# A change to a kernel

A Trainium2 kernel in raw Bass. Each change is traced through the code before it is run; then its result is given, and at the end why.

## The inputs

From the reference program:

~~~python
D_MODEL = 1024
BATCH = 1
SEQ = 256
DEPTH = 1
HEAD_DIM = 64
DSA_HEADS = 16
DSA_KV_DIM = 64
IDX_HEADS = 8
IDX_DIM = 32
DSA_TOPK = 256
NSA_HEADS = 16
NSA_KV_HEADS = 2
NSA_GROUP = NSA_HEADS // NSA_KV_HEADS
CMP_BLOCK = 32
CMP_STRIDE = 16
SEL_BLOCK = 64
SEL_TOPN = 4
WINDOW = 512
SSD_INNER = 2 * D_MODEL
SSD_HEAD_DIM = 64
SSD_HEADS = SSD_INNER // SSD_HEAD_DIM
SSD_GROUPS = 4
SSD_HPG = SSD_HEADS // SSD_GROUPS
SSD_STATE = 128
SSD_CONV_DIM = SSD_INNER + 2 * SSD_GROUPS * SSD_STATE
CONV_WIDTH = 4
SSD_CHUNK = 128
D_FF = 4 * D_MODEL
Q_BLOCK = 128
EPS = 1e-6
NEG = -1e30
IN_SPLITS = (DSA_HEADS * HEAD_DIM, DSA_KV_DIM, DSA_KV_DIM, IDX_HEADS * IDX_DIM, IDX_DIM, IDX_HEADS,
             NSA_HEADS * HEAD_DIM, 6 * NSA_KV_HEADS * HEAD_DIM, 3 * NSA_HEADS,
             SSD_INNER, SSD_CONV_DIM, SSD_HEADS, 3 * D_MODEL)
D_IN = sum(IN_SPLITS)
DEPTH_2 = 2
EPS_RMS = 1e-6
EPS_LN = 1e-5
W_CONV = D_MODEL
CONV_K = 31
W_POOL = D_MODEL
POOL_WINDOWS = (2, 4, 8, 16)
def setup_inputs(seed=0):
    out = dict(first_inputs(seed))
    for name, value in second_inputs(seed + 1).items():
        if name != "x":
            out[name + "_2"] = value
    return out
def setup_inputs(seed=0):
    import zlib
    import numpy as np
    out = dict(_drawn_inputs(seed))
    spreads = {}
    factors = {'dsa_q_norm': 8.0,
     'dsa_k_norm': 8.0,
     'nsa_q_norm': 8.0,
     'nsa_k_norm': 8.0,
     'nsa_cmp_pos': 8.0,
     'ssd_conv_b': 3.809,
     'ssd_d': 6.833,
     'ssd_norm_g': 5.202,
     'norm2_g': 3.207,
     'norm_even_2': 7.798,
     'conv_a_b_2': 61.642,
     'ln_a_g_2': 64.0,
     'ln_a_b_2': 64.0,
     'pool_b_2': 31.372,
     'pool_scale_2': 2.826,
     'norm_odd_2': 39.04,
     'conv_c_b_2': 36.08,
     'b_rg_2': 195.674,
     'b_ig_2': 64.0,
     'final_norm_2': 23.088}
    for name, (base, spread) in spreads.items():
        noise = np.random.default_rng([zlib.crc32(name.encode()), seed]).standard_normal(out[name].shape)
        drawn = base * np.exp(spread * noise) if base else spread * noise
        out[name] = jnp.asarray(drawn.astype(out[name].dtype))
    for name, factor in factors.items():
        out[name] = (out[name] * factor).astype(out[name].dtype)
    return out
~~~

## The kernel

This version passes the check below. Parts that the changes do not touch are left out, as marked.

~~~python
from contextlib import ExitStack
import concourse.bass as bass
from concourse import mybir
F32 = mybir.dt.float32
F32R = mybir.dt.float32r
ALU = mybir.AluOpType
ACT = mybir.ActivationFunctionType
AX = mybir.AxisListType
P = 128
S = 256
NT = S // P
D = 1024
KD = D // P
HD = 64
NEG = -1e30
MARK = -3e38
TOPK = 64
SCALE = HD ** -0.5
N_CMP = 15
SSD_H = 32
FFC = 4 * D // P
LRU_H = 12
CONV_K = 31
WINDOWS = (2, 4, 8, 16)
RING = 5
HIS = 3
AHEAD = 2
TOK = 408
TOK_IW, TOK_NG, TOK_DT, TOK_DV, TOK_VS, TOK_VW = 0, 8, 56, 88, 152, 280
COLUMNS = [("norm1", 8), ("dq_g", 1), ("dk_g", 1), ("nq_g", 1), ("nk_g", 3), ("cmp_pos", 64),
           ("ssd_cw", 96), ("ssd_cb", 24), ("ssd_d", 16), ("ssd_g", 16), ("norm2", 8),
           ("even_g", 8), ("even_cw", 248), ("even_cb", 8), ("ln_g", 8), ("ln_b", 8), ("pool_b", 8),
           ("pool_s", 8), ("odd_g", 8), ("odd_cw", 48), ("odd_cb", 12), ("b_rg", 12), ("b_ig", 12),
           ("lam", 12), ("final_g", 8)]
AT, _n = {}, 0
for _name, _w in COLUMNS:
    AT[_name] = _n
    _n += _w
NCOLS = _n
PHASES = [("iq", 2, 8), ("ik", 1, 8), ("dk", 1, 8), ("kc", 1, 8), ("vc", 1, 8), ("ks", 1, 8), ("kw", 1, 8),
          ("dq", 8, 8), ("nq", 8, 8), ("xbc", 24, 8), ("sz", 16, 8), ("mg", 24, 8),
          ("br_dsa", 8, 8), ("br_nsa", 8, 8), ("br_ssd", 8, 16), ("w_out", 8, 8),
          ("ff1", 32, 8), ("ff2", 8, 32), ("val_glu", 16, 8), ("b_val", 8, 8), ("b_gate", 8, 8),
          ("a_gate", 8, 8), ("pool", 8, 2), ("even_yb", 8, 8), ("even_ya", 8, 8), ("xr", 12, 8), ("gate", 12, 8),
          ("rg_ig", 24, 1), ("odd_out", 8, 12)]
ON_VECTOR = {"br_dsa", "br_nsa", "br_ssd", "w_out", "ff2", "even_yb", "even_ya", "odd_out"}
PLAIN = {"br_dsa", "br_nsa", "b_val", "pool", "rg_ig"}
XT, HH, HL, DQ, NQ, SZ, XB, MGA, MGB, XD = 0, 8, 16, 24, 32, 40, 56, 80, 88, 96
KCP, DK, KC, VC, KS, KW = 40, 44, 45, 46, 47, 48
WTOK, HF0 = 56, 69
WCMP = 80
RL, IDX = 96, 100
IQ, IKZ = 112, 114
XW, HST = 112, 116
HF = 116
FFH, FFL, FFR, FFS = 24, 56, 88, 92
UB, VA, TA, AC, GA, GB, BV, DP, YA, YB, YAL, YBL, SQ = 24, 33, 41, 49, 57, 65, 73, 82, 90, 98, 106, 33, 114
XC, U2, TI, GG, LA, R2, W1, LYH, LYL = 24, 36, 48, 60, 72, 84, 96, 36, 72
ARENA = 124
def schedule():
    out = []
    jobs = {name: [("job", name, i) for i in range(n)] for name, n, _ in PHASES}
    def squared(q, projections):
        for c, job in enumerate(projections):
            out.extend([job, ("nsq", q, c)])
            if c >= 1:
                out.append(("nsum", q, c - 1))
        out.extend([("nsum", q, 7), ("norm", q)])
    out += [("nsq", 0, c) for c in range(8)] + [("nsum", 0, c) for c in range(8)] + [("norm", 0)] + [("split", "h0", c) for c in range(8)] + [("fills",), ("tok", 0), ("tok", 1)]
    for name in ("iq", "ik", "dk", "kc", "vc", "ks", "kw"):
        out += jobs[name]
    out += [("cmp_in",), ("cmp_mm",)]
    out += [("qsq", 0), ("qsq", 1), ("qap", 0), ("qsq", 2), ("qap", 1), ("qsq", 3), ("qap", 2), ("qap", 3)]
    for n, job in enumerate(jobs["dq"] + jobs["nq"]):
        out.append(job)
        if n >= 1:
# ... lines 77 to 106 left out
    at = 0
# ... lines 108 to 135 left out
    pool, a_gate, even_yb = jobs["pool"], jobs["a_gate"], jobs["even_yb"]
    val_glu, b_val = jobs["val_glu"], jobs["b_val"]
# ... lines 138 to 160 left out
    xr, rg_ig = jobs["xr"], jobs["rg_ig"]
# ... lines 162 to 170 left out
    for j in range(12):
        out.append(jobs["gate"][j])
        if j < 3:
            out += [("lru", 6 + 2 * j), ("lru", 7 + 2 * j)]
# ... lines 175 to 180 left out
        if j >= 4:
            out.append(("scanout", j - 4))
    for h in range(9, 12):
        out += [("scan", h), ("scanout", h - 1)]
    out += [("scanout", 11)] + [("split", "ly", c) for c in range(12)]
    squared(4, jobs["odd_out"])
    out.append(("store",))
    at, splits = 0, {}
    order = [s for s in out if s[0] == "job"]
    starts = []
    for s in order:
        starts += [s] * {name: k for name, _, k in PHASES}[s[1]]
    units = len(starts) // 8
    for u in range(units):
        if starts[8 * u][1] not in PLAIN:
            splits.setdefault(("tok", 0) if u < AHEAD else starts[8 * (u - AHEAD)], []).append(("wsplit", u))
    final = []
    for s in out:
        final += splits.get(s, []) + [s]
    out = final
    assert len(set(out)) == len(out)
    return out
def psum_tenants(steps):
    turns = {"proj": [], "score": [], "turn": [], "pv": [], "mean": []}
    where = {}
    def add(group, key, readers):
        where[key] = (group, len(turns[group]))
        turns[group].append(readers)
    for s in steps:
        k = s[0]
        if k == "job":
            add("proj", s, "D" if s[1] in ON_VECTOR else "A")
        elif k in ("tok", "cmp_mm", "idx", "cbt", "st"):
            add("score", s, "A")
        elif k in ("sA", "pA"):
# ... lines 216 to 221 left out
        elif k in ("vcmp", "pT", "sB", "btr"):
# ... lines 223 to 229 left out
        elif k in ("norm", "qsq", "acum", "ynorm"):
# ... lines 231 to 236 left out
def program(nc, x_t, w_stream, w_tok, w_cmp, cols, rows, out):
# ... lines 238 to 241 left out
    at = 0
# ... lines 243 to 257 left out
    with ExitStack() as ctx:
        def sb(name, shape):
            return ctx.enter_context(nc.sbuf_tensor(name, shape, F32))
        def psum(name, shape):
            return ctx.enter_context(nc.psum_tensor(name, shape, F32))
        sems = {}
        def sem(name):
            if name not in sems:
                sems[name] = ctx.enter_context(nc.semaphore(name))
            return sems[name]
        def under(name, shape, back):
            return nc.alloc_sbuf_tensor_at(name, shape, F32R, offset=nc.sbuf_base - back)
        arena = sb("arena", [P, ARENA, S])
        arena_r = [under(f"arena_r{c}", [P, 4, S], (ARENA - c) * S * 4) for c in range(0, ARENA, 4)]
        ring = sb("ring", [P, RING, 8, P])
        ring_lo = under("ring_lo", [P, RING, 8, P], RING * 8 * P * 4)
        ring_hi = ctx.enter_context(nc.sbuf_tensor("ring_hi", [P, HIS, 8, P], F32R))
        par = sb("par", [P, NCOLS])
        row = sb("row", [P, 2 * SSD_H])
        tok = sb("tok", [P, NT, TOK])
        sbuf_s = sb("sbuf_s", [P, 4, 512])
        sbuf_t = sb("sbuf_t", [P, 2, 512])
        raw = sb("raw", [P, 3, 3 + S])
        th = sb("th", [P, 3, S])
        sqb = sb("sqb", [P, 2, S])
        root = sb("root", [P, 2, S])
        rinv = sb("rinv", [P, S])
        kk_d = sb("kk_d", [P, 2, S])
        kk_s = sb("kk_s", [P, 2, 2, S])
        kk_w = sb("kk_w", [P, 2, 2, S])
        kk_c = sb("kk_c", [P, 2, 2, 32])
        kcr = sb("kcr", [P, 2, 2, 32])
        vcl = sb("vcl", [P, 4, P])
        pc = arena[:, RL:RL + 2, :].rearrange("p c s -> p (c s)").rearrange("p (h n) -> p h n", n=32)
        ec = arena[:, RL + 2, :].rearrange("p (h n) -> p h n", n=16)
        rq = sb("rq", [P, 64])
        pct = arena[:, IQ:IQ + 4, :].rearrange("p (t c) s -> p t (c s)", t=NT)
        bmt = kk_d[:, :, :].rearrange("p a s -> p (a s)").rearrange("p (g n) -> p g n", g=4)
        cbt = kk_s[:, :, :, :].rearrange("p t a s -> p t (a s)")
        caus = sb("caus", [P, NT, S])
        jneg = sb("jneg", [P, P])
        dmask = arena[:, IDX + 2:IDX + 4, :]
        ident = sb("ident", [P, P])
        ones = sb("ones", [P, P])
        mean_d = sb("mean_d", [P, P])
        mean_h = sb("mean_h", [P, P])
        upper = sb("upper", [P, P])
        cneg = sb("cneg", [P, NT, 16])
        cvis = sb("cvis", [P, NT, 16])
        icnt = sb("icnt", [P, 4, 16])
        small = sb("small", [P, 64])
        gates = sb("gates", [P, NT, 48])
        sp = sb("sp", [P, 6, 76])
        dta = sb("dta", [P, 64])
        ea = sb("ea", [P, 32])
        ac = sb("ac", [P, 96])
        dec = sb("dec", [P, 32])
        half = sb("half", [P, 160])
        m8 = sb("m8", [P, 8])
        srow = sb("srow", [P, 4, 8])
        crow = row[:, 0:48].rearrange("p (r h) -> p r h", r=3)
        ytmp = pct[:, 0, 0:2 * P].rearrange("p (c i) -> p c i", c=2)
        wtmp = kk_w[:, :, :, :].rearrange("p a b s -> p a (b s)")[:, :, 0:272]
        bank = {"proj": [psum(f"p_proj{i}", [P, 512]) for i in range(3)],
                "score": [psum(f"p_score{i}", [P, 512]) for i in range(2)],
                "turn": [psum("p_turn", [P, 512])]}
        bank["pv"] = [psum("p_pv", [P, 512])]
        bank["mean"] = [psum("p_mean", [P, 512])]
        filled = {g: sem(f"{g}_filled") for g in turns}
        read = {(g, e): sem(f"{g}_read_{'act' if e == 'A' else 'dve'}") for g in turns for e in "AD"}
        w_in = [sem(f"w_in{i}") for i in range(RING)]
        def A(c, n=1):
            return arena[:, c, :] if n == 1 else arena[:, c:c + n, :]
        def R(c):
            return arena_r[c // 4][:, c % 4, :]
        def flat(c, n):
            return arena[:, c:c + n, :].rearrange("p c s -> p (c s)")
        wtok = flat(WTOK, 13)[:, 0:8 * TOK].rearrange("p (k n) -> p k n", k=8)
        wcmp = flat(WCMP, 8).rearrange("p (v m e) -> p v m e", v=2, m=16)
# ... lines 337 to 342 left out
        def col(name, i=0):
            return par[:, AT[name] + i:AT[name] + i + 1]
        def slot(key):
            g, n = where[key]
            return bank[g][n % slots[g]][:, 0:256 if g == "mean" else 512]
        def turn(key):
            return where[key][1]
        def readers_done(eng, key):
            g, n = where[key]
            prev = n - slots[g]
            if prev >= 0:
                for e in turns[g][prev]:
                    eng.wait_ge(read[g, e], sum(e in r for r in turns[g][:prev + 1]))
        def was_read(eng, key, reader="A"):
            g, n = where[key]
            eng.wait_ge(read[g, reader], sum(reader in r for r in turns[g][:n + 1]))
        parts = {"y": (lambda c: A(SZ + c), lambda c: R(XB + c), lambda c: R(XD + c), "yf_ready", "P"),
                 "mix": (lambda c: A(MGA + c), lambda c: R(HH + c), lambda c: R(HL + c), "mixf_ready", "P"),
                 "ff": (lambda c: A(FFS + c % 4), lambda c: R(FFH + c), lambda c: R(FFL + c), "ffs_ready", "D"),
                 "ya": (lambda c: A(SQ + c), lambda c: R(YA + c), lambda c: R(YAL + c), "yaf_ready", "P"),
                 "yb": (lambda c: A(GB + c), lambda c: R(YB + c), lambda c: R(YBL + c), "ybf_ready", "P"),
                 "ly": (lambda c: A(GG + c), lambda c: R(LYH + c), lambda c: R(LYL + c), "lyf_ready", "P")}
        for q in range(4):
            src = HF0 if q == 0 else HF
            parts[f"h{q}"] = (lambda c, src=src: A(src + c), lambda c: R(HH + c), lambda c: R(HL + c),
                              "hf_ready", "P")
        def source_count(tag, c):
            return c + 1 + (8 * int(tag[1]) if tag[0] == "h" else 0)
        split_units = [s[1] for s in steps if s[0] == "wsplit"]
        hi_slot = {u: n % HIS for n, u in enumerate(split_units)}
        hi_before = {u: split_units[n - HIS] if n >= HIS else None for n, u in enumerate(split_units)}
        hi_turn = {u: n + 1 for n, u in enumerate(split_units)}
        unit_of = {}
        for s in order:
            for b in range(first[s], first[s] + blocks[s]):
                unit_of.setdefault(b // 8, s[1])
        def on_gpsimd(u):
            if unit_of[u] in ("val_glu", "b_gate", "a_gate", "even_yb", "xr", "gate"):
                return True
            if unit_of[u] in ("xbc",):
                return hi_turn[u] % 3 > 0
            return hi_turn[u] % 2 == 0
        lo_turn = {}
        for side in (True, False):
            for n, u in enumerate([u for u in split_units if on_gpsimd(u) == side]):
                lo_turn[u] = n + 1
        def remainder(eng, u):
            eng.wait_ge(sem("w_hi_ready"), hi_turn[u])
            return eng.tensor_tensor(ring_lo[:, u % RING, :, :].rearrange("p k n -> p (k n)"),
                                     ring[:, u % RING, :, :].rearrange("p k n -> p (k n)"),
                                     ring_hi[:, hi_slot[u], :, :].rearrange("p k n -> p (k n)").bitcast(F32),
                                     ALU.subtract)
        def part_remainder(eng, tag, c):
            src, hi, lo, _, _ = parts[tag]
            eng.wait_ge(sem(f"hi_{tag}"), c + 1)
            return eng.tensor_tensor(lo(c), src(c), hi(c).bitcast(F32), ALU.subtract)
        qn = [(A(DK), S, 52), (A(KS), S, 54), (A(KW), S, 55),
              (kcr[:, 0, :, :].rearrange("p g n -> p (g n)"), 64, 53)]
        def soft(i):
            if i < 16:
                return i // 8, i % 8, kk_d[:, :, :], DQ, dmask, TOK_DV, None
            u, kind = (i - 16) // 2, (i - 16) % 2
            t, c = u // 8, u % 8
            g = c // 4
            kk = (kk_w if kind else kk_s)[:, g, :, :]
            return t, c, kk, NQ, caus, (TOK_VW if kind else TOK_VS) + 64 * g, kind + 1
        CONSTS, ZEROS = 6 + 4 * 16, 22
        SMALL_ZEROS = 14
        block = ctx.enter_context(nc.Block())
        @block.sync
        def _(sp_eng):
            sp_eng.dma_start(arena[:, XT:XT + 8, :], x_t).then_inc(sem("x_in"), 16)
            sp_eng.dma_start(par[:, :], cols).then_inc(sem("par_in"), 16)
            sp_eng.dma_start(wtok, w_tok).then_inc(sem("wtok_in"), 16)
            for u in range(n_units):
                if u >= RING:
                    sp_eng.wait_ge(filled["proj"], used[u - RING])
                sp_eng.dma_start(ring[:, u % RING, :, :].rearrange("p k n -> p (k n)"),
                                 w_stream[u]).then_inc(w_in[u % RING], 16)
            sp_eng.wait_ge(sem("hf_ready"), 40)
            sp_eng.dma_start(out, arena[:, HF:HF + 8, :]).then_inc(sem("stored"), 16)
            sp_eng.wait_ge(sem("stored"), 16)
        @block.gpsimd
        def _(pool):
            consts = sem("consts")
            counts, last = {}, []
            def note(semaphore):
                n = str(semaphore.name)
                counts[n] = counts.get(n, 0) + 1
                last[:] = [semaphore, counts[n]]
            def settle():
                if last:
                    pool.wait_ge(*last)
            def link(ins):
                ins.then_inc(sem("pool_chain"), 1)
                note(sem("pool_chain"))
                settle()
            n = [0]
            def const(ins):
                ins.then_inc(consts, 1)
                note(consts)
                n[0] += 1
# ... lines 445 to 462 left out
            for s in steps:
# ... lines 464 to 484 left out
                elif k == "uE":
# ... lines 486 to 490 left out
                    if t == 1:
                        e = sbuf_t[:, i % 2, :].rearrange("p (h i) -> p h i", h=4)
                        link(pool.tensor_tensor(e, e, A(XB + 20 + g)[:, P:S].unsqueeze(1).to_broadcast([P, 4, P]),
                                                ALU.mult))
                    if i == 0:
                        was_read(pool, ("cbt", 1))
                    pool.tensor_tensor(
                        l, l, cbt[:, t, P * g:P * g + P].unsqueeze(1).to_broadcast([P, 4, P]),
                        ALU.mult).then_inc(sem("m_ready"), 1); note(sem("m_ready"))
                elif k == "job" and s[1] == "mg":
                    j = s[2]
                    was_read(pool, s)
                    gate = A((MGA if j < 8 else MGB) + j % 8)
                    pool.tensor_scalar(gate, gate, 0.5, 0.5, ALU.mult, ALU.add)\
                        .then_inc(sem("mg_ready"), 1); note(sem("mg_ready"))
                elif k == "wsplit" and on_gpsimd(s[1]):
                    remainder(pool, s[1]).then_inc(sem("w_lo_pool"), 1); note(sem("w_lo_pool"))
                elif k == "split" and parts[s[1]][4] == "P":
                    part_remainder(pool, s[1], s[2]).then_inc(sem(f"lo_{s[1]}"), 1)
                    note(sem(f"lo_{s[1]}"))
                elif k == "pads":
                    was_read(pool, ("job", "ff2", 7), "D")
                    pool.memset(ub[:, :, 0:30], 0.0).then_inc(sem("pads_ready"), 1); note(sem("pads_ready"))
                    pool.memset(bv[:, :, 0:16], 0.0).then_inc(sem("pads_ready"), 1); note(sem("pads_ready"))
                elif k == "winsum":
                    c = s[1]
                    g, w = c // 2, WINDOWS[c // 2]
                    was_read(pool, ("job", "b_val", c))
                    if c == 0:
                        pool.wait_ge(sem("pads_ready"), 2)
                    src, reach, flip = bv[:, c, :], 1, 0
                    while reach < w:
                        dst = wtmp[:, flip, :]
                        lo = 2 * reach - 1
                        link(pool.tensor_tensor(dst[:, lo:272], src[:, lo:272], src[:, lo - reach:272 - reach],
# ... lines 526 to 532 left out
        def _(act):
# ... lines 534 to 536 left out
            def note(semaphore):
                n = str(semaphore.name)
                counts[n] = counts.get(n, 0) + 1
                last[:] = [semaphore, counts[n]]
            def settle():
                if last:
                    act.wait_ge(*last)
            def link(ins):
                ins.then_inc(sem("act_chain"), 1)
                note(sem("act_chain"))
                settle()
            def take(key):
                act.wait_ge(filled[where[key][0]], turn(key) + 1)
                return slot(key)
            act.wait_ge(sem("zeros"), SMALL_ZEROS)
            ths = [0]
            for s in steps:
# ... lines 554 to 557 left out
                elif k == "tok":
                    ps = take(s)
                    act.activation(tok[:, s[1], :], ps[:, 0:TOK], ACT.Copy).then_inc(read["score", "A"], 1); note(read["score", "A"])
                elif k == "softplus":
                    act.wait_ge(read["score", "A"], 2)
# ... lines 563 to 566 left out
                    act.wait_ge(sem("abs_ready"), 1)
                    act.activation(sp[:, 1, :], sp[:, 1, :], ACT.Exp, scale=-1.0).then_inc(sem("expabs_ready"), 1); note(sem("expabs_ready"))
                elif k == "acum":
                    ps = take(s)
                    act.activation(ac[:, :], ps[:, 0:96], ACT.Copy).then_inc(read["mean", "A"], 1); note(read["mean", "A"])
                    act.wait_ge(sem("decarg_ready"), 1)
                    act.activation(dec[:, :], dec[:, :], ACT.Exp).then_inc(sem("dec_ready"), 1); note(sem("dec_ready"))
# ... lines 574 to 613 left out
                elif k == "pT":
                    act.activation(pct[:, s[1], :], take(s), ACT.Copy).then_inc(read["turn", "A"], 1)
                elif k == "sE":
                    i = s[1]
# ... lines 618 to 625 left out
                elif k == "sB":
# ... lines 627 to 629 left out
                    if i >= 2:
                        act.wait_ge(sem("pv_done"), i - 1)
                    act.activation(sbuf_t[:, i % 2, 0:256 * (t + 1)], ps[:, 0:256 * (t + 1)], ACT.Copy)\
                        .then_inc(read["turn", "A"], 1); note(read["turn", "A"])
                elif k == "sC" and s in where:
                    i = s[1]
                    t, c, _, q, _, _, _ = soft(i)
                    act.wait_ge(sem("pv_done"), i + 1)
                    act.activation(A(q + c)[:, P * t:P * t + P], slot(s)[:, 0:P], ACT.Copy)\
                        .then_inc(read["pv", "A"], 1); note(read["pv", "A"])
# ... lines 640 to 649 left out
                elif k == "cbt":
                    ps = take(s)
                    act.activation(cbt[:, s[1], :], ps, ACT.Copy).then_inc(read["score", "A"], 1); note(read["score", "A"])
                elif k == "st":
                    g = s[1]
                    ps = take(s)
                    act.activation(hst[:, 512 * g:512 * g + 512], ps, ACT.Copy).then_inc(read["score", "A"], 1); note(read["score", "A"])
                elif k == "uE":
                    i = s[1]
                    if i >= 8:
                        key = ("uA", i)
                        ps = take(key)
                        was_read(act, key, "D")
                        if i == 8:
                            act.wait_ge(sem("pv_done"), 48)
                        elif i >= 10:
                            act.wait_ge(sem("pv_done"), 48 + i - 1)
                        act.activation(sbuf_t[:, i % 2, :], ps, ACT.Exp).then_inc(read["score", "A"], 1)
                        note(read["score", "A"])
                    act.wait_ge(sem("seg_ready"), i + 1)
                    l = sbuf_s[:, i % 4, :]
                    act.activation(l, l, ACT.Exp).then_inc(sem("l_ready"), 1); note(sem("l_ready"))
                elif k == "wsplit":
                    u = s[1]
                    act.wait_ge(w_in[u % RING], 16 * (u // RING + 1))
                    if hi_before[u] is not None:
                        act.wait_ge(filled["proj"], used[hi_before[u]])
                    act.activation(ring_hi[:, hi_slot[u], :, :].rearrange("p k n -> p (k n)"),
                                   ring[:, u % RING, :, :].rearrange("p k n -> p (k n)"), ACT.Copy)\
                        .then_inc(sem("w_hi_ready"), 1); note(sem("w_hi_ready"))
                elif k == "split":
                    _, tag, c = s
                    src, hi, lo, ready, _ = parts[tag]
                    act.wait_ge(sem(ready), source_count(tag, c))
                    act.activation(hi(c), src(c), ACT.Copy).then_inc(sem(f"hi_{tag}"), 1)
                    note(sem(f"hi_{tag}"))
                elif k == "ynorm":
                    ps = take(s)
                    act.activation(root[:, 0, :], ps, ACT.Sqrt, bias=small[:, 0:1], scale=0.5).then_inc(read["mean", "A"], 1); note(read["mean", "A"])
                elif k == "ln":
                    ps = take(s)
                    act.activation(root[:, 1, :], ps, ACT.Copy).then_inc(read["mean", "A"], 1); note(read["mean", "A"])
                elif k == "lnv":
                    ps = take(s)
                    act.activation(root[:, 0, :], ps, ACT.Sqrt, bias=small[:, 1:2]).then_inc(read["mean", "A"], 1); note(read["mean", "A"])
                elif k == "lnout":
                    c = s[1]
                    act.wait_ge(sem("ln_z"), c + 1)
                    link(act.activation(A(AC + c), A(AC + c), ACT.Identity, bias=half[:, 8 + c:9 + c],
                                        scale=half[:, c:c + 1]))
                    act.activation(A(SQ + c), A(AC + c), ACT.Tanh).then_inc(sem("ln_tanh"), 1); note(sem("ln_tanh"))
                elif k == "lru":
# ... lines 702 to 710 left out
                elif k == "job" and s[1] not in ON_VECTOR:
# ... lines 712 to 715 left out
                    if name == "pool":
                        act.activation(A(HF + j), ps, ACT.Identity, bias=half[:, 56 + j:57 + j],
                                       scale=col("pool_s", j)).then_inc(done, 1); note(done)
                    elif name == "iq":
                        act.activation(A(IQ + j), ps, ACT.Copy).then_inc(done, 1); note(done)
                    elif name == "ik":
                        act.wait_ge(sem("zeros"), ZEROS)
# ... lines 723 to 725 left out
                    elif name in ("dk", "kc", "vc", "ks", "kw"):
                        to = {"dk": DK, "kc": KC, "vc": VC, "ks": KS, "kw": KW}[name]
                        act.activation(A(to), ps, ACT.Copy).then_inc(done, 1); note(done)
                    elif name in ("dq", "nq"):
                        n = j if name == "dq" else 8 + j
# ... lines 731 to 742 left out
                    elif name == "mg":
                        if j >= 16:
                            was_read(act, ("job", "br_nsa", j - 16), "D")
                        act.activation(A((MGA if j < 8 else MGB) + j % 8), ps, ACT.Tanh, scale=0.5).then_inc(done, 1); note(done)
                    elif name == "ff1":
                        if j >= 4:
                            act.wait_ge(sem("ffs_ready"), j - 3)
                        act.activation(A(FFR + j % 4), ps, ACT.Relu).then_inc(done, 1); note(done)
                    elif name == "val_glu":
                        c = j // 2
                        if j % 2 == 0:
                            act.activation(A(VA + c), ps, ACT.Copy, scale=0.5).then_inc(done, 1); note(done)
                        else:
                            act.activation(A(TA + c), ps, ACT.Tanh, scale=0.5).then_inc(done, 1); note(done)
                    elif name == "b_val":
                        if j == 0:
                            act.wait_ge(sem("pads_ready"), 2)
                        act.activation(A(DP + j), ps, ACT.Copy)
                        act.activation(bv[:, j, 16:16 + S], ps, ACT.Copy, scale=1.0 / WINDOWS[j // 2]).then_inc(done, 1); note(done)
                    elif name in ("sz", "a_gate", "b_gate", "gate"):
                        to = {"sz": SZ, "a_gate": GA, "b_gate": GB, "gate": GG}[name]
# ... lines 764 to 770 left out
                        if b >= 3:
                            act.wait_ge(sem("gated"), b - 2)
                        act.activation(th[:, b % 3, :], ps, ACT.Tanh, scale=0.5).then_inc(done, 1); note(done)
                    elif name == "rg_ig":
                        h = j // 2
                        if j % 2 == 0:
                            link(act.activation(A(U2 + h), ps, ACT.Tanh, bias=half[:, 16 + h:17 + h], scale=0.5))
                            act.activation(A(U2 + h), A(U2 + h), ACT.Tanh, bias=half[:, 40 + h:41 + h],
                                           scale=half[:, 40 + h:41 + h]).then_inc(done, 1); note(done)
                        else:
                            act.activation(A(TI + h), ps, ACT.Tanh, bias=half[:, 28 + h:29 + h], scale=0.5)\
                                .then_inc(done, 1); note(done)
        @block.vector
        def _(dve):
            counts, last = {}, []
            def note(semaphore):
                n = str(semaphore.name)
                counts[n] = counts.get(n, 0) + 1
                last[:] = [semaphore, counts[n]]
            def settle():
                if last:
                    dve.wait_ge(*last)
            def link(ins):
                ins.then_inc(sem("dve_chain"), 1)
                note(sem("dve_chain"))
                settle()
            def pair(ins):
                ins.then_inc(sem("dve_chain"), 1)
                note(sem("dve_chain"))
                dve.wait_ge(sem("dve_chain"), counts[str(sem("dve_chain").name)] - 1)
            def take(key):
                dve.wait_ge(filled[where[key][0]], turn(key) + 1)
                return slot(key)
            zeros = [0]
            def fill(ap, value):
                dve.memset(ap, value).then_inc(sem("zeros"), 1)
                note(sem("zeros"))
                zeros[0] += 1
# ... lines 809 to 826 left out
            link(dve.tensor_scalar(half[:, 16:40], par[:, AT["b_rg"]:AT["b_rg"] + 24], 0.5, None, ALU.mult))
            link(dve.tensor_scalar(half[:, 64:160], par[:, AT["ssd_cw"]:AT["ssd_cw"] + 96], 0.5, None, ALU.mult))
            link(dve.tensor_scalar(par[:, AT["ssd_cb"]:AT["ssd_cb"] + 24], par[:, AT["ssd_cb"]:AT["ssd_cb"] + 24],
                                   0.5, None, ALU.mult))
            link(dve.tensor_tensor(half[:, 56:64], par[:, AT["pool_b"]:AT["pool_b"] + 8],
                                   par[:, AT["pool_s"]:AT["pool_s"] + 8], ALU.mult))
            link(dve.tensor_tensor(half[:, 52:53], col("dk_g"), col("dq_g"), ALU.mult))
            link(dve.tensor_scalar(half[:, 53:56], par[:, AT["nk_g"]:AT["nk_g"] + 3], col("nq_g"), None, ALU.mult))
            sq = sem("sq_ready")
            ths = [0]
            for s in steps:
                k = s[0]
                settle()
                if k == "nsq":
                    _, q, c = s
                    h = HF0 if q == 0 else HF
                    if q == 0 and c == 0:
                        dve.wait_ge(sem("x_in"), 16)
                    dve.tensor_tensor(A(h + c), A(XT + c), A(XT + c), ALU.mult).then_inc(sq, 1); note(sq)
                elif k == "norm":
                    q = s[1]
                    h = HF0 if q == 0 else HF
                    was_read(dve, s)
                    link(dve.reciprocal(rinv[:, :], root[:, 0, :]))
                    g = ("norm1", "norm2", "even_g", "odd_g", "final_g")[q]
                    for c in range(8):
                        dve.scalar_tensor_tensor(out=A(h + c), in0=A(XT + c), scalar=col(g, c), in1=rinv[:, :],
                                                 op0=ALU.mult, op1=ALU.mult).then_inc(sem("hf_ready"), 1)
                        note(sem("hf_ready"))
                elif k == "wsplit" and not on_gpsimd(s[1]):
                    remainder(dve, s[1]).then_inc(sem("w_lo_dve"), 1); note(sem("w_lo_dve"))
                elif k == "split" and parts[s[1]][4] == "D":
                    part_remainder(dve, s[1], s[2]).then_inc(sem(f"lo_{s[1]}"), 1)
                    note(sem(f"lo_{s[1]}"))
                elif k == "ffsq":
                    j = s[1]
                    was_read(dve, ("job", "ff1", j))
                    if j >= 4:
                        dve.wait_ge(sem("hi_ff"), j - 3)
                    dve.tensor_tensor(A(FFS + j % 4), A(FFR + j % 4), A(FFR + j % 4), ALU.mult)\
                        .then_inc(sem("ffs_ready"), 1); note(sem("ffs_ready"))
                elif k == "fills":
                    for tile in (kcr, raw, kk_d, kk_s, kk_w, kk_c, vcl):
                        fill(tile[:], 0.0)
                    fill(ikz, 0.0)
                    assert zeros[0] == ZEROS
                elif k == "softplus":
                    dve.wait_ge(sem("zeros"), ZEROS)
                    was_read(dve, ("tok", 1))
                    dve.wait_ge(sem("row_in"), 16)
                    for t in range(NT):
                        dve.tensor_tensor(sp[:, 0, 32 * t:32 * t + 32], tok[:, t, TOK_DT:TOK_DT + 32], row[:, 0:32],
                                          ALU.add)
                    link(dve.tensor_scalar(sp[:, 0, 64:76], par[:, AT["lam"]:AT["lam"] + 12], -1.0, None, ALU.mult))
                    dve.scalar_tensor_tensor(out=sp[:, 1, :], in0=sp[:, 0, :], scalar=-1.0, in1=sp[:, 0, :],
                                             op0=ALU.mult, op1=ALU.max)\
# ... lines 883 to 1066 left out
                elif k == "uA":
# ... lines 1068 to 1071 left out
                    if i >= 4:
                        dve.wait_ge(sem("pv_done"), 48 + i - 3)
                    else:
                        dve.wait_ge(sem("pv_done"), 48)
                    dve.tensor_tensor(x, ps, ac[:, 32 * t + 4 * hq:32 * t + 4 * hq + 4].unsqueeze(2)
                                      .to_broadcast([P, 4, P]), ALU.subtract).then_inc(read["score", "D"], 1); note(read["score", "D"])
# ... lines 1078 to 1080 left out
                elif k == "uB":
                    i = s[1]
                    t, hq = i // 8, i % 8
                    dve.wait_ge(sem("pv_done"), 48 + i + 1)
                    ps = slot(s)
                    if i == 0:
# ... lines 1087 to 1202 left out
        def _(pe):
            pe.wait_ge(sem("zeros"), SMALL_ZEROS)
            for s in steps:
# ... lines 1206 to 1314 left out
                elif k == "sC":
# ... lines 1316 to 1326 left out
                    for h in range(2):
                        for kt in range(t + 1):
                            n = 2 * kt + h
                            mm = pe.matmul(ps[64 * h:64 * h + 64, 0:P], tok[:, kt, v:v + 64],
                                           sbuf_t[:, i % 2, P * n:P * n + P], start=(gate is None and kt == 0),
                                           stop=(kt == t and gate in (None, 2)), skip_group_check=True)
                    mm.then_inc(sem("pv_done"), 1)
                elif k == "xtr":
                    i = s[1]
# ... lines 1336 to 1371 left out
                elif k == "uB":
# ... lines 1373 to 1379 left out
                    for h in range(4):
# ... lines 1381 to 1384 left out
                        if t == 1:
                            mm = pe.matmul(o, hst[:, 64 * head:64 * head + 64], sbuf_t[:, i % 2, P * h:P * h + P],
                                           start=False, stop=True, skip_group_check=True)
                    mm.then_inc(sem("pv_done"), 1)
                elif k == "ynorm":
                    readers_done(pe, s)
# ... lines 1391 to 1404 left out
                elif k == "job":
# ... lines 1406 to 1427 left out
                        rhs = [A(XC + j // 2)]
                    else:
                        rhs = [(parts[tag][1](c), parts[tag][2](c)) for c in range(n)]
                    for c in range(n):
                        b = b0 + c
                        u = b // 8
                        if name in PLAIN:
                            if b % 8 == 0:
                                pe.wait_ge(w_in[u % RING], 16 * (u // RING + 1))
                            mm = pe.matmul(slot(s)[:, 0:S], ring[:, u % RING, b % 8, :], rhs[c],
                                           start=(c == 0), stop=(c == n - 1))
                        else:
                            if j == 0:
                                pe.wait_ge(sem(f"lo_{tag}"), c + 1)
                            if b % 8 == 0:
                                pe.wait_ge(sem("w_lo_pool" if on_gpsimd(u) else "w_lo_dve"), lo_turn[u])
                            w_hi, w_lo = ring_hi[:, hi_slot[u], b % 8, :], ring_lo[:, u % RING, b % 8, :]
                            hi, lo = rhs[c]
                            pe.matmul(slot(s)[:, 0:S], w_hi, hi, start=(c == 0), stop=False)
                            pe.matmul(slot(s)[:, 0:S], w_hi, lo, start=False, stop=False)
                            mm = pe.matmul(slot(s)[:, 0:S], w_lo, hi, start=False, stop=(c == n - 1))
                        if b % 8 == 7 or c == n - 1:
                            mm.then_inc(filled["proj"], 1)
def kernel(**inputs):
    import numpy as np
    import concourse.bacc as bacc
    from concourse.bass_utils import run_bass_kernel_spmd
    a = {k: np.asarray(v) for k, v in inputs.items()}
    w = a["w_in"][0]
    cuts = np.cumsum([0, 1024, 64, 64, 256, 32, 8, 1024, 768, 48, 2048, 3072, 32, 3072])
    (dq, dk, dv, iq, ik, iw, nq, nkv, ng, sz, xbc, dt, mg) = [w[:, cuts[i]:cuts[i + 1]] for i in range(13)]
    kc, vc, ks, vs, kw, vw = [nkv[:, 128 * i:128 * i + 128] for i in range(6)]
    def tiles(m):
        K, N = m.shape
        return m.reshape(K // 128, 128, N // 128, 128).transpose(2, 0, 1, 3)
    even = a["w_in_even_2"][0]
    val, glu, a_gate, b_val, b_gate = [even[:, 1024 * i:1024 * i + 1024] for i in range(5)]
    odd = a["w_in_odd_2"][0]
    weights = {
# ... lines 1467 to 1469 left out
        "br_dsa": tiles(a["w_br_dsa"][0]), "br_nsa": tiles(a["w_br_nsa"][0]), "br_ssd": tiles(a["w_br_ssd"][0]),
        "w_out": tiles(a["w_out"][0]), "ff1": tiles(a["w_ff1"][0]), "ff2": tiles(a["w_ff2"][0]),
        "val_glu": np.stack([tiles(val), tiles(glu)], axis=1).reshape(16, 8, 128, 128),
        "b_val": tiles(b_val), "b_gate": tiles(b_gate), "a_gate": tiles(a_gate),
        "pool": a["pool_w_2"][0].reshape(4, 2, 128, 2, 128).transpose(0, 3, 1, 2, 4).reshape(8, 2, 128, 128),
        "even_ya": tiles(a["w_out_even_2"][0][:D]), "even_yb": tiles(a["w_out_even_2"][0][D:]), "xr": tiles(odd[:, :1536]), "gate": tiles(odd[:, 1536:]),
        "rg_ig": np.stack([a["w_rg_2"][0], a["w_ig_2"][0]], axis=1).reshape(24, 1, 128, 128),
        "odd_out": tiles(a["w_out_odd_2"][0]),
# ... lines 1478 to 1486 left out
    def chunks(v):
        return v.reshape(-1, 128).T
    def twice(v):
        return np.concatenate([v, v]).reshape(128, 1)
# ... lines 1491 to 1512 left out
    aps = [nc.dram_tensor(k, v.shape, mybir.dt.from_np(v.dtype), kind="ExternalInput").ap() for k, v in arrays.items()]
    out = nc.dram_tensor("out_t", (128, 8, 256), F32, kind="ExternalOutput").ap()
# ... lines 1515 to 1519 left out
~~~

## The check

Each version is built for the chip and then run in the instruction-level simulator with its race detector on. The run must end, and the outputs must be finite and agree with the reference within bounds. A version can fail by a data race, a semaphore race, a deadlock, NaN or inf, wrong values, a read of memory that it has not written, or a refusal by the build. The simulator fills memory that was never written with NaN and refuses most reads of bytes that still belong to an earlier tile.

## Change 1, to the kernel above

~~~diff
--- before.py
+++ after.py
@@ -44,6 +44,7 @@
           ("a_gate", 8, 8), ("pool", 8, 2), ("even_yb", 8, 8), ("even_ya", 8, 8), ("xr", 12, 8), ("gate", 12, 8),
           ("rg_ig", 24, 1), ("odd_out", 8, 12)]
 ON_VECTOR = {"br_dsa", "br_nsa", "br_ssd", "w_out", "ff2", "even_yb", "even_ya", "odd_out"}
+ADDED = {"ff1", "ff2", "val_glu", "b_gate", "a_gate", "even_yb", "even_ya", "xr", "gate", "odd_out"}
 PLAIN = {"br_dsa", "br_nsa", "b_val", "pool", "rg_ig"}
 XT, HH, HL, DQ, NQ, SZ, XB, MGA, MGB, XD = 0, 8, 16, 24, 32, 40, 56, 80, 88, 96
 KCP, DK, KC, VC, KS, KW = 40, 44, 45, 46, 47, 48
@@ -193,7 +194,8 @@
     units = len(starts) // 8
     for u in range(units):
         if starts[8 * u][1] not in PLAIN:
-            splits.setdefault(("tok", 0) if u < AHEAD else starts[8 * (u - AHEAD)], []).append(("wsplit", u))
+            ahead = AHEAD + (starts[8 * u][1] in ADDED)
+            splits.setdefault(("tok", 0) if u < ahead else starts[8 * (u - ahead)], []).append(("wsplit", u))
     final = []
     for s in out:
         final += splits.get(s, []) + [s]
@@ -276,7 +278,9 @@
         row = sb("row", [P, 2 * SSD_H])
         tok = sb("tok", [P, NT, TOK])
         sbuf_s = sb("sbuf_s", [P, 4, 512])
+        minus_s = under("minus_s", [P, 2, 8, P], 4 * 512 * 4)
         sbuf_t = sb("sbuf_t", [P, 2, 512])
+        minus_t = under("minus_t", [P, 1, 8, P], 2 * 512 * 4)
         raw = sb("raw", [P, 3, 3 + S])
         th = sb("th", [P, 3, S])
         sqb = sb("sqb", [P, 2, S])
@@ -284,6 +288,7 @@
         rinv = sb("rinv", [P, S])
         kk_d = sb("kk_d", [P, 2, S])
         kk_s = sb("kk_s", [P, 2, 2, S])
+        hi_kk = under("hi_kk", [P, 1, 8, P], 4 * S * 4)
         kk_w = sb("kk_w", [P, 2, 2, S])
         kk_c = sb("kk_c", [P, 2, 2, 32])
         kcr = sb("kcr", [P, 2, 2, 32])
@@ -369,13 +374,22 @@
         def source_count(tag, c):
             return c + 1 + (8 * int(tag[1]) if tag[0] == "h" else 0)
         split_units = [s[1] for s in steps if s[0] == "wsplit"]
-        hi_slot = {u: n % HIS for n, u in enumerate(split_units)}
-        hi_before = {u: split_units[n - HIS] if n >= HIS else None for n, u in enumerate(split_units)}
         hi_turn = {u: n + 1 for n, u in enumerate(split_units)}
         unit_of = {}
         for s in order:
             for b in range(first[s], first[s] + blocks[s]):
                 unit_of.setdefault(b // 8, s[1])
+        added = {u: n for n, u in enumerate(u for u in split_units if unit_of[u] in ADDED)}
+        hi_slot, hi_before, holds = {}, {}, {}
+        for n, u in enumerate(split_units):
+            hi_slot[u] = added[u] % (HIS + 1) if u in added else n % HIS
+            hi_before[u] = holds.get(hi_slot[u])
+            holds[hi_slot[u]] = u
+        def w_hi_of(u):
+            return hi_kk[:, 0, :, :] if hi_slot[u] == HIS else ring_hi[:, hi_slot[u], :, :]
+        def minus_of(u):
+            return minus_t[:, 0, :, :] if added[u] % 3 == 2 else minus_s[:, added[u] % 3, :, :]
+        lo_added = [sem(f"w_lo_added{n}") for n in range(3)]
         def on_gpsimd(u):
             if unit_of[u] in ("val_glu", "b_gate", "a_gate", "even_yb", "xr", "gate"):
                 return True
@@ -384,13 +398,13 @@
             return hi_turn[u] % 2 == 0
         lo_turn = {}
         for side in (True, False):
-            for n, u in enumerate([u for u in split_units if on_gpsimd(u) == side]):
+            for n, u in enumerate([u for u in split_units if u not in added and on_gpsimd(u) == side]):
                 lo_turn[u] = n + 1
         def remainder(eng, u):
             eng.wait_ge(sem("w_hi_ready"), hi_turn[u])
             return eng.tensor_tensor(ring_lo[:, u % RING, :, :].rearrange("p k n -> p (k n)"),
                                      ring[:, u % RING, :, :].rearrange("p k n -> p (k n)"),
-                                     ring_hi[:, hi_slot[u], :, :].rearrange("p k n -> p (k n)").bitcast(F32),
+                                     w_hi_of(u).rearrange("p k n -> p (k n)").bitcast(F32),
                                      ALU.subtract)
         def part_remainder(eng, tag, c):
             src, hi, lo, _, _ = parts[tag]
@@ -503,6 +517,12 @@
                     gate = A((MGA if j < 8 else MGB) + j % 8)
                     pool.tensor_scalar(gate, gate, 0.5, 0.5, ALU.mult, ALU.add)\
                         .then_inc(sem("mg_ready"), 1); note(sem("mg_ready"))
+                elif k == "wsplit" and s[1] in added:
+                    u = s[1]
+                    pool.wait_ge(sem("w_hi_ready"), hi_turn[u])
+                    pool.dma_start(ring[:, u % RING, :, :].rearrange("p k n -> p (k n)"),
+                                   minus_of(u).rearrange("p k n -> p (k n)").bitcast(F32),
+                                   accum_op=ALU.add).then_inc(lo_added[added[u] % 3], 16)
                 elif k == "wsplit" and on_gpsimd(s[1]):
                     remainder(pool, s[1]).then_inc(sem("w_lo_pool"), 1); note(sem("w_lo_pool"))
                 elif k == "split" and parts[s[1]][4] == "P":
@@ -674,9 +694,17 @@
                     act.wait_ge(w_in[u % RING], 16 * (u // RING + 1))
                     if hi_before[u] is not None:
                         act.wait_ge(filled["proj"], used[hi_before[u]])
-                    act.activation(ring_hi[:, hi_slot[u], :, :].rearrange("p k n -> p (k n)"),
-                                   ring[:, u % RING, :, :].rearrange("p k n -> p (k n)"), ACT.Copy)\
-                        .then_inc(sem("w_hi_ready"), 1); note(sem("w_hi_ready"))
+                    if u in added and added[u] < 3:
+                        act.wait_ge(sem("pv_done"), 48 + 16)
+                    ins = act.activation(w_hi_of(u).rearrange("p k n -> p (k n)"),
+                                         ring[:, u % RING, :, :].rearrange("p k n -> p (k n)"), ACT.Copy)
+                    if u in added:
+                        if added[u] >= 3:
+                            act.wait_ge(lo_added[added[u] % 3], 16 * (added[u] // 3))
+                        ins = act.activation(minus_of(u).rearrange("p k n -> p (k n)"),
+                                             ring[:, u % RING, :, :].rearrange("p k n -> p (k n)"), ACT.Copy,
+                                             scale=-1.0)
+                    ins.then_inc(sem("w_hi_ready"), 1); note(sem("w_hi_ready"))
                 elif k == "split":
                     _, tag, c = s
                     src, hi, lo, ready, _ = parts[tag]
@@ -853,7 +881,7 @@
                         dve.scalar_tensor_tensor(out=A(h + c), in0=A(XT + c), scalar=col(g, c), in1=rinv[:, :],
                                                  op0=ALU.mult, op1=ALU.mult).then_inc(sem("hf_ready"), 1)
                         note(sem("hf_ready"))
-                elif k == "wsplit" and not on_gpsimd(s[1]):
+                elif k == "wsplit" and s[1] not in added and not on_gpsimd(s[1]):
                     remainder(dve, s[1]).then_inc(sem("w_lo_dve"), 1); note(sem("w_lo_dve"))
                 elif k == "split" and parts[s[1]][4] == "D":
                     part_remainder(dve, s[1], s[2]).then_inc(sem(f"lo_{s[1]}"), 1)
@@ -1440,8 +1468,11 @@
                             if j == 0:
                                 pe.wait_ge(sem(f"lo_{tag}"), c + 1)
                             if b % 8 == 0:
-                                pe.wait_ge(sem("w_lo_pool" if on_gpsimd(u) else "w_lo_dve"), lo_turn[u])
-                            w_hi, w_lo = ring_hi[:, hi_slot[u], b % 8, :], ring_lo[:, u % RING, b % 8, :]
+                                if u in added:
+                                    pe.wait_ge(lo_added[added[u] % 3], 16 * (added[u] // 3 + 1))
+                                else:
+                                    pe.wait_ge(sem("w_lo_pool" if on_gpsimd(u) else "w_lo_dve"), lo_turn[u])
+                            w_hi, w_lo = w_hi_of(u)[:, b % 8, :], ring_lo[:, u % RING, b % 8, :]
                             hi, lo = rhs[c]
                             pe.matmul(slot(s)[:, 0:S], w_hi, hi, start=(c == 0), stop=False)
                             pe.matmul(slot(s)[:, 0:S], w_hi, lo, start=False, stop=False)
~~~

### Trace

1. Hunks in order.
- `ADDED` names ten job phases.
- `schedule`: a `wsplit` of an added unit is placed 3 units ahead instead of 2.
- `minus_s` (8192 B) aliases all of `sbuf_s`; `minus_t` (4096 B) aliases all of `sbuf_t`; both are F32R.
- `hi_kk` (4096 B, `back` = 4·256·4) aliases all of `kk_s`, which `cbt` also views.
- `added`, four hi slots for added units, `hi_before` from `holds`, semaphores `w_lo_added0..2`.
- `lo_turn` drops added units; `remainder` uses `w_hi_of`.
- GpSimd: an accumulating DMA from `minus_of(u)` into `ring[:, u % RING]`, +16 on `lo_added`.
- ScalarE: a wait on `pv_done` 64, the hi copy, a wait on `lo_added`, and the negated copy, which alone increments `w_hi_ready`.
- VectorE skips added units.
- TensorE waits on `lo_added` and reads `w_hi_of(u)`.

2. Unit numbers. Blocks before ff1: 16+8·6+64+64+192+128+192+64+64+128+64 = 1024. If ff1 follows in stream order, it starts at unit 128 with added index 0. The aliases take no new space, and three semaphores are added. The job order in `schedule` is partly left out.

3. Values. ScalarE writes hi = round_r(w) into an F32R tile and minus = round_r(−w). The DMA adds minus to `ring`, giving w − hi if rounding is symmetric in sign. TensorE reads these bytes as `ring_lo`, the F32R alias of `ring`. Both DMA operands are F32, so there is no cast. The Trainium skill, page "DMA: Bandwidth & Descriptors", allows accumulation only from GpSimd, and that is the issuing engine here. The remainder is not rounded to F32R by an engine; it is already small, so the effect on values is negligible. Whether the build accepts bytes written under the F32 name and consumed under the F32R name is not shown.

4. Does the DMA overwrite `ring` before the hi copy has read it? GpSimd waits for `w_hi_ready >= hi_turn[u]`. That increment sits on the minus copy, issued after the hi copy on ScalarE. The Trainium skill, page "PSUM — Partial Sum Buffer", calls ScalarE's queue strict FIFO and says engine-attached increments fire on completion. There is still one increment per split unit, so `hi_turn` counts hold. The hi copy carries no increment of its own. The passing `b_val` branch also has an unsignalled first activation. The order rests on the FIFO statement: TensorE's read of hi follows hi copy, minus copy, `w_hi_ready`, DMA, `lo_added`.

5. `lo_added` counts. For added index n, the semaphore is n%3 and TensorE waits for 16·(n//3+1). n=0 waits for 16 on semaphore 0; n=3 waits for 32 on semaphore 0; n=40 waits for 224 on semaphore 1. Can two DMAs on one semaphore be in flight together? The DMA for n needs `w_hi_ready`, which follows `act.wait_ge(lo_added[n % 3], 16 * (n // 3))`, the full completion of DMA n−3. Only one is in flight per semaphore, and the same wait frees the minus slot. Does DMA n's increment overtake TensorE's wait for n−3? A later increment only raises the count, and the value 16·(n//3) is reached only by DMA n−3. For n ≥ 4, ScalarE also waits for `used[n-4]`, not n−3, so TensorE's wait for n−3 may run after the count has moved on. It is still first met by a single increment.

6. Hi slot reuse. The last plain-scheme units before ff1 use slots `n % 3`; added units 0..3 use slots 0, 1, 2, 3. `hi_before` now names the real previous holder. It is taken in `split_units` order, which is ScalarE's issue order, and ScalarE waits for `filled["proj"] >= used[...]`. Overwrites are therefore ordered.

7. Deadlock at the hi slots near the boundary? Added unit 128 is split before the job of unit 125, in the same list as non-added unit 127 (127−2 = 125), after it. The split order is 125, 126, 127, 128, with slots n%3. Count the split units before 128: 128 units less the 16 of `br_dsa` and `br_nsa` gives 112. Unit 127 has index 111 and slot 0, unit 126 has slot 2, and unit 125 has slot 1. Unit 128 has added index 0 and slot 0, so `hi_before[128]` = 127.

8. Follow that wait. ScalarE, at a step placed before job 125, waits for `filled["proj"] >= used[127]`. TensorE must run units 125, 126 and 127, which are `w_out` jobs 5, 6 and 7. Their splits are already issued on ScalarE before this wait. `w_out` is in `ON_VECTOR`, so VectorE reads their PSUM banks and ScalarE is not needed for them. The remainders of 126 and 127 on GpSimd or VectorE come before `wsplit` 128 in step order. GpSimd blocks at `wsplit` 128 but has no printed duty for `w_out`. Job 125 reuses the bank of job 122, also read by VectorE. The `mix` splits precede `w_out` job 0. One open point is `squared`, which places `nsq` (VectorE) and `nsum` between the jobs. The handler of `nsum` is left out; `("norm", q)` comes only after the last job. As printed, TensorE reaches 127 and the wait clears, at the cost of a stall.

9. The next units. 129 (slot 1) waits for 125, 130 (slot 2) waits for 126, and 131 (slot 3) has no predecessor. Unit 132 is split before job 129 and waits for 128, which is earlier. In steady state, u is split before job u−3 and waits for u−4. The ring load of u waits for `used[u-5]`, also earlier where each job is one unit. `PLAIN` units between added ones only increase the distance. After ff1, every non-`PLAIN` phase is in `ADDED`, so no second boundary of this kind arises.

10. Aliased scratch. `pv_done` 64 = 48 `sC` + 16 `uB`. The last TensorE read of `sbuf_t` is in `uB`. `sbuf_s` is read by `uB` through `m_ready`, whose GpSimd instruction is the printed last reader of `cbt`, that is, of `kk_s`. Unit 131 (n=3), the first writer of `hi_kk`, has no such wait itself, but it follows units 128–130 on ScalarE, which passed it. The `uB` steps precede `br_ssd`, well before job 125, so the wait can be met. `uB` waiting on `m_ready` lies in omitted lines. Later uses of `sbuf_s`, `sbuf_t` or `kk_s` do not appear in the printed lines; `wtmp` uses `kk_w`. Each alias is written in full under its own name before it is read.

11. Refill of `ring`. The load of u+5 waits for `used[u]`, which follows TensorE's wait on `lo_added`. No other access falls inside the accumulate.

12. Weighing. No printed line gives a certain fault. The riskiest accesses are the accumulating DMA into `ring`, closed by `pool.wait_ge(sem("w_hi_ready"), hi_turn[u])`, and the boundary wait of unit 128 on unit 127, which VectorE's reading of `w_out` lets through. Residual risks are a build objection to unrounded F32R operands, the unsignalled hi copy, and omitted schedule lines. The forecast is a pass.

Verdict before the run: it passes the check (chance of passing: 60 in 100).

### Result

The version read memory that it had not written, or went out of bounds.

~~~text
RuntimeError: Attempt to read data for sbuf tensor ring_lo_80 (id: 39) accessed memory that's potentially conflicting with
  - ring (line 262, 
~~~

## Trying a fix

The message, cut after `ring (line 262, `, refuses a read through `ring_lo` of bytes that now belong to `ring`. The new `pool.dma_start(ring[:, u % RING, :, :]...` leaves an added unit's remainder under the name `ring`, and TensorE then reads it as `ring_lo`. Before the change `remainder` wrote `ring_lo` first. Step 3 left this mixture of names open; step 10's claim that every alias is written under its own name overlooks `ring_lo`. Renaming the destination alone would make the accumulate read foreign bytes. One repair keeps one name from first write to matmul: add `ring` into the F32R `minus_of(u)` that ScalarE wrote, and let TensorE read that. The minus slot must then stay until TensorE has used added unit n-3, so ScalarE's wait moves from `lo_added` to `filled["proj"]`.

~~~diff
--- before.py
+++ after.py
@@ -521,6 +521,6 @@
                     u = s[1]
                     pool.wait_ge(sem("w_hi_ready"), hi_turn[u])
-                    pool.dma_start(ring[:, u % RING, :, :].rearrange("p k n -> p (k n)"),
-                                   minus_of(u).rearrange("p k n -> p (k n)").bitcast(F32),
+                    pool.dma_start(minus_of(u).rearrange("p k n -> p (k n)"),
+                                   ring[:, u % RING, :, :].rearrange("p k n -> p (k n)"),
                                    accum_op=ALU.add).then_inc(lo_added[added[u] % 3], 16)
                 elif k == "wsplit" and on_gpsimd(s[1]):
@@ -701,5 +701,5 @@
                     if u in added:
                         if added[u] >= 3:
-                            act.wait_ge(lo_added[added[u] % 3], 16 * (added[u] // 3))
+                            act.wait_ge(filled["proj"], used[list(added)[added[u] - 3]])
                         ins = act.activation(minus_of(u).rearrange("p k n -> p (k n)"),
                                              ring[:, u % RING, :, :].rearrange("p k n -> p (k n)"), ACT.Copy,
@@ -1473,5 +1473,6 @@
                                 else:
                                     pe.wait_ge(sem("w_lo_pool" if on_gpsimd(u) else "w_lo_dve"), lo_turn[u])
-                            w_hi, w_lo = w_hi_of(u)[:, b % 8, :], ring_lo[:, u % RING, b % 8, :]
+                            w_hi = w_hi_of(u)[:, b % 8, :]
+                            w_lo = minus_of(u)[:, b % 8, :] if u in added else ring_lo[:, u % RING, b % 8, :]
                             hi, lo = rhs[c]
                             pe.matmul(slot(s)[:, 0:S], w_hi, hi, start=(c == 0), stop=False)
~~~

ScalarE, the DMA and TensorE now use an added remainder under one name, and `ring` is only read there. The `filled` wait follows TensorE's wait on `lo_added`, so one DMA per semaphore still holds. New risks are an accumulate that casts F32 into F32R, which the build may refuse, and a split that waits for unit n-3 although it stands before that job; its inputs precede it in the printed order. The odds are about even. Chance of passing: 52 in 100.

The patched version passed the check.

The pass confirms a remainder written and read under one name, and that the build takes the F32-to-F32R accumulate; it was not run on a chip. The patch cures the fault, but the minus copy now waits for TensorE to finish added unit n-3, which gives up some of ScalarE's lead. The forecast's "its inputs precede it in the printed order" reaches only as far as the printed lines: parts of `schedule` are left out, so the run, not the print, shows that the new wait does not deadlock.

## Why change 1 failed

The check's description supplies the rule: most reads of bytes that still belong to an earlier tile are refused. In the original kernel, `remainder` rewrote each slot as `ring_lo` after the load and so protected TensorE's read. Harm on a chip is unclear: the wait on `lo_added` orders that read after the DMA, and the Trainium skill, page "DMA: Bandwidth & Descriptors", says a float32r destination always casts, which the failing DMA's F32 destination does not.

The trace in hindsight. Step 3 reached the place and left it open: "Whether the build accepts bytes written under the F32 name and consumed under the F32R name is not shown." It put the question to the build, although the check's description assigns it to the simulator. Listing the writers of `ring_lo` would have decided it: the only printed one is `remainder`, and added units no longer reach it on GpSimd or VectorE.

Step 10 applied the right test, "Each alias is written in full under its own name before it is read", but only to the new aliases. Step 3's "negligible" effect on values was asserted without support. Step 12 then forecast a pass over an open step, and its sentence "No printed line gives a certain fault" is false: the printed DMA into `ring` and the printed read of `ring_lo` together give the fault.

The counts in steps 2, 5, 7 and 9 recount correctly. The unsignalled hi copy and the wait of unit 128 on unit 127, two risks that the trace named, stand unchanged in the patched version, which passed.

To carry over. When a change removes or replaces the instruction that writes one of two aliased SBUF tensors, list for every remaining read of that alias the last writer of its bytes and the tensor name it wrote under. Old aliases need this check as much as new ones.
